# A change to a kernel

A Trainium2 kernel in Tile. Each change is traced through the code before it is run; then its result is given, and at the end why.

## The inputs

From the reference program:

~~~python
D_MODEL = 1024
BATCH = 1
SEQ = 512
DEPTH = 1
CHUNK = 64
Q_BLOCK = 128
GLA_HEADS = 4
GLA_DK = 64
GLA_DV = 128
GLA_LOWRANK = 16
GLA_TAU = 16.0
FOX_HEADS = 8
FOX_HD = 64
D_FF = 2816
CONV_W = 3
EPS = 1e-6
GLA_WIDTH = GLA_HEADS * GLA_DV
FOX_WIDTH = FOX_HEADS * FOX_HD
IN_SPLITS = (GLA_HEADS * GLA_DK, GLA_HEADS * GLA_DK, GLA_WIDTH, GLA_WIDTH, GLA_LOWRANK,
             FOX_WIDTH, FOX_WIDTH, FOX_WIDTH, FOX_HEADS, D_MODEL, D_MODEL)
IN_COLS = sum(IN_SPLITS)
IN_OFFSETS = tuple(int(v) for v in np.cumsum(IN_SPLITS)[:-1])
kernel_name = 'hybrid_gla_fox_convffn_block'
_drawn_inputs = setup_inputs
def setup_inputs(seed: int = 0) -> dict:
    key = jax.random.key(seed)
    ks = jax.random.split(key, 20)
    L = DEPTH
    nrm = jax.random.normal
    return {
        'x': nrm(ks[0], (BATCH, SEQ, D_MODEL), jnp.float32),
        'norm_mix_g': 1.0 + 0.02 * nrm(ks[1], (L, D_MODEL), jnp.float32),
        'w_in': nrm(ks[2], (L, D_MODEL, IN_COLS), jnp.float32) * D_MODEL ** -0.5,
        'gla_alpha_w2': nrm(ks[3], (L, GLA_LOWRANK, GLA_HEADS * GLA_DK), jnp.float32) * GLA_LOWRANK ** -0.5,
        'gla_alpha_b': 0.1 * nrm(ks[4], (L, GLA_HEADS * GLA_DK), jnp.float32),
        'gla_out_norm_g': 1.0 + 0.02 * nrm(ks[5], (L, GLA_WIDTH), jnp.float32),
        'fox_forget_b': 3.0 + nrm(ks[6], (L, FOX_HEADS), jnp.float32),
        'fox_q_norm_g': 1.0 + 0.02 * nrm(ks[7], (L, FOX_HD), jnp.float32),
        'fox_k_norm_g': 1.0 + 0.02 * nrm(ks[8], (L, FOX_HD), jnp.float32),
        'gate_b': 0.1 * nrm(ks[9], (L, 2, D_MODEL), jnp.float32),
        'w_gla_branch': nrm(ks[10], (L, GLA_WIDTH, D_MODEL), jnp.float32) * GLA_WIDTH ** -0.5,
        'w_fox_branch': nrm(ks[11], (L, FOX_WIDTH, D_MODEL), jnp.float32) * FOX_WIDTH ** -0.5,
        'w_out': nrm(ks[12], (L, D_MODEL, D_MODEL), jnp.float32) * D_MODEL ** -0.5,
        'norm_ffn_g': 1.0 + 0.02 * nrm(ks[13], (L, D_MODEL), jnp.float32),
        'w_up': nrm(ks[14], (L, D_MODEL, 2 * D_FF), jnp.float32) * D_MODEL ** -0.5,
        'conv_w': nrm(ks[15], (L, CONV_W, D_FF), jnp.float32) * CONV_W ** -0.5,
        'conv_b': 0.02 * nrm(ks[16], (L, D_FF), jnp.float32),
        'w_down': nrm(ks[17], (L, D_FF, D_MODEL), jnp.float32) * D_FF ** -0.5,
        'norm_final_g': 1.0 + 0.02 * nrm(ks[18], (D_MODEL,), jnp.float32),
    }
def setup_inputs(seed=0):
    import zlib
    import numpy as np
    out = dict(_drawn_inputs(seed))
    spreads = {}
    factors = {'norm_mix_g': 3.38,
     'gla_alpha_b': 3.805,
     'gla_out_norm_g': 8.0,
     'fox_q_norm_g': 8.0,
     'fox_k_norm_g': 8.0,
     'gate_b': 3.737,
     'norm_ffn_g': 11.284,
     'conv_b': 16.702,
     'norm_final_g': 8.444}
    for name, (base, spread) in spreads.items():
        noise = np.random.default_rng([zlib.crc32(name.encode()), seed]).standard_normal(out[name].shape)
        drawn = base * np.exp(spread * noise) if base else spread * noise
        out[name] = __import__('jax').numpy.asarray(drawn.astype(out[name].dtype))
    for name, factor in factors.items():
        out[name] = (out[name] * factor).astype(out[name].dtype)
    return out
~~~

## The kernel

This version passes the check below. Parts that the changes do not touch are left out, as marked.

~~~python
from contextlib import ExitStack
import concourse.bass as bass
import concourse.tile as tile
from concourse import mybir
from concourse._compat import with_exitstack
from concourse.masks import make_identity
F32 = mybir.dt.float32
F32R = mybir.dt.float32r
BF16 = mybir.dt.bfloat16
I32 = mybir.dt.int32
AF = mybir.ActivationFunctionType
ALU = mybir.AluOpType
AX = mybir.AxisListType
PSUM = bass.MemoryType.PSUM
P = 128
T = 512
NT = T // P
D = 1024
KD = D // P
DFF = 2816
NF = DFF // P
CH = 64
NC = T // CH
GH, GDK, GDV, GLR = 4, 64, 128, 16
FH, FD = 8, 64
EPS = 1e-6
TAU = 16.0
C_MIX, C_FFN, C_AB, C_OG, C_GB, C_CW, C_CB, C_FB, C_QG, C_KG = 0, 8, 16, 18, 22, 38, 104, 126, 127, 128
NPP = 129
H = T // 2
KB = NF // 2
NPB = (KB + 1) // 2
NTAIL = 5
NSPARE = 4
# ... lines 35 to 52 stand in the diff
NRAW = 2
NW = 3
NCL = 2
NSS = (NF - NCL) // 2
WIDE = range(1, NSS - 1)
PRELOADED = 2
# ... lines 59 to 75 stand in the diff
def hybrid_kernel(ctx: ExitStack, tc, xT, xt, wp, wu, wd, wf, wn, pp, aw2, fing, out):
    nc = tc.nc
    mm = nc.tensor.matmul
    cpool = ctx.enter_context(tc.tile_pool(name="cpool", bufs=1))
    wpool = ctx.enter_context(tc.tile_pool(name="wpool", bufs=1))
    banks_of = {}
    es_ps = []
    def psum(keep=0, **tags):
        while len(es_ps) > keep:
            es_ps.pop().close()
        for tag, bufs in tags.items():
            es_ps.append(ExitStack())
            banks_of[tag] = es_ps[-1].enter_context(
                tc.tile_pool(name="ps_" + tag, bufs=bufs, space=PSUM, reuse_waits="tile")
# ... lines 90 to 92 left out
    def pmm():
        return bank("mm")
# ... lines 95 to 100 left out
    dpool = ctx.enter_context(tc.tile_pool(name="dpool", bufs=1, space=bass.MemoryType.DRAM))
    wsum = [dpool.tile([P, KB * 512], F32, name=f"wsum{i}") for i in range(4)]
    b11, b12, b21, b22 = (wd[i] for i in range(4))
    down_blocks = [b11, wsum[0], wsum[1], b21, wsum[2], b22, wsum[3]]
    copies_at, adds_at = {}, {}
    def parts_at(at, found, todo):
        parts = [(i, b, slice(j * 1024, min((j + 1) * 1024, KB * 512))) for i, b in todo for j in range(NPB)]
# ... lines 108 to 128 stand in the diff
        nonlocal rotation
# ... lines 130 to 139 stand in the diff
                fresh(o11[HELD.index(c)])
    for p in OUT[1:]:
        for r in range(2):
            new, before, place = {
                2: (o21, None, "raw"), 3: (o22, None, "rawz"), 7: (o12, 3, None), 5: (o12, None, "zr"),
                6: (o22, 5, None), 4: (o21, 6, None),
            }[p]
            at_out[p, r] = len(recipes)
            recipes.append((new[r], at_out[before, r] if before else None, 1024, place))
    recipes += [(w, None, 1024, "raw" if i > 1 else "rawz") for i, w in enumerate(wps[n_out + 8 :])]
    steps = sorted((7 * g + at, g, p) for g in range(NSS) for p, at in SLOT.items())
    steps = [(g, p) for _, g, p in steps]
    NPLAIN = len(recipes)
    at_step = {}
    def place_of(g, b):
        return f"raw{2 * (g % 2) + (b + g // 2) % 2}"
    last_places = ["raw", place_of(NSS, 0), place_of(NSS, 1), "raw", place_of(NSS + 1, 0), place_of(NSS + 1, 1)]
    last_pieces = []
    for b in down_blocks:
        for i in range(NPB):
            m = min(1024, KB * 512 - i * 1024)
            last_pieces.append((b[:, i * 1024 : i * 1024 + m], None, m, last_places[len(last_pieces) % 6]))
    NP = len(recipes) + len(steps) + len(last_pieces)
    at_last = []
    for g, p in steps:
        u11, u12, u21, u22 = (wu[i][:, g * 1024 : (g + 1) * 1024] for i in range(4))
        new, before, place = {
            1: (u11, None, "raw"), 2: (u21, None, "raw"), 3: (u22, None, place_of(g, 1)), 7: (u12, 3, None),
            5: (u12, None, place_of(g, 0)), 6: (u22, 5, None), 4: (u21, 6, None),
        }[p]
        at_step[g, p] = len(recipes)
        recipes.append((new, at_step[g, before] if before else None, 1024, place))
        if g == NSS - 1 and p in EARLY:
            at_last.append(len(recipes))
            recipes.append(last_pieces[len(at_last) - 1])
    for r in last_pieces[len(at_last) :]:
        at_last.append(len(recipes))
        recipes.append(r)
    then = {}
# ... lines 179 to 192 stand in the diff
        if g + 1 < NSS:
            if g > 0:
                behind(at_step[g, 2], "sum", at_step[g + 1, 5], at_step[g + 1, 1])
            behind(at_step[g, 1], "load", at_step[g + 1, 1])
            behind(at_step[g, 2], "load", at_step[g + 1, 2])
        if g + 2 < NSS:
            behind(at_step[g, 7], "load", at_step[g + 2, 5])
            behind(at_step[g, 4], "load", at_step[g + 2, 3])
    behind(NPLAIN - 2, "load", at_step[0, 1])
    behind(NPLAIN - 1, "load", at_step[0, 2])
# ... lines 203 to 208 stand in the diff
    def load_raw(n):
        new, _, m, place = recipes[n]
        if n < KD:
            raws[n] = slabs[n]
        elif place in raw_pools:
            raws[n] = raw_pools[place].tile([P, 1024], F32, tag=place, name=place, bufs=NRAW)
        else:
            raws[n] = rawx_pool[0].tile([P, 1024], F32, tag=place, name="rawx")
        for c in (slice(0, WF // 2), slice(WF // 2, WF)) if n == 0 else (slice(0, m),):
            last_load[:] = [nc.sync.dma_start(raws[n][:, c], new[:, c])]
    def load_ahead(n):
        for i in range(n, min(NPLAIN, n + 2 * NRAW)):
            if i not in raws and recipes[i][1] is None:
                load_raw(i)
    def split_next():
# ... lines 224 to 226 left out
        raw, m = raws[n], recipes[n][2]
        if n in spare:
            hi, lo = spare[n]()
        else:
            hi = wpool.tile([P, 1024], F32R, tag="wh", name="wh", bufs=NW)
            lo = wpool.tile([P, 1024], F32R, tag="wl", name="wl", bufs=NW)
        if n < KD:
            if n > 0:
                copied[:] = [nc.scalar.copy(out=hi[:, :WF], in_=raw)]
                copied.append(nc.vector.tensor_sub(out=lo[:, :WF], in0=raw, in1=hi[:, :WF].bitcast(F32)))
# ... lines 237 to 267 left out
    def piece(ahead=NW):
        n = taken[0]
        taken[0] += 1
        split_to(n + ahead + sum(i in spare for i in range(n, n + ahead)))
        return splits[n]
    def mm3(ps, ah, al, bh, bl, start, stop, **k):
        mm(ps, lhsT=ah, rhs=bh, start=start, stop=False, **k)
        mm(ps, lhsT=ah, rhs=bl, start=False, stop=False, **k)
        mm(ps, lhsT=al, rhs=bh, start=False, stop=stop, **k)
    def feature_tile(ps, w, xh, xl, w0=0, nk=KD, m=P):
        wh, wl = w
# ... lines 279 to 281 left out
    def token_group(xh, xl, done, n_pieces=4, per=2, n_ax=0):
        banks = []
        last = n_pieces * per - 1
        for i in range(n_pieces):
            wh, wl = piece()
            for tt in range(NT):
                if i == 0:
                    banks.append(pax() if tt < n_ax else pmm())
                t = slice(tt * P, (tt + 1) * P)
                for j in range(per):
                    k = i * per + j
                    c = slice(j * 512, (j + 1) * 512)
                    mm3(banks[tt], xh[k][:, t], xl[k][:, t], wh[:, c], wl[:, c], k == 0, k == last)
                if k == last:
                    done(tt, banks[tt])
                yield
# ... lines 298 to 307 left out
        for _ in range(3):
# ... lines 309 to 312 left out
    for _ in range(NWARM):
# ... lines 314 to 317 left out
    ident = cpool.tile([P, P], F32, name="ident")
# ... lines 319 to 324 left out
    def col(c, rows=P):
        return ppt[:rows, c : c + 1]
# ... lines 327 to 337 left out
    rt = cpool.tile([P, NT], F32, name="rt")
    rb = cpool.tile([P, T], F32, name="rb")
    cpool.tile([P, 80], F32, name="padc")
    def rms_of_sum(s, dst_t, dst_b, pool, tag, between=lambda: None):
        ps = pax()
        for tt in range(NT):
# ... lines 344 to 348 left out
        ps = pax()
        for tt in range(NT):
# ... lines 351 to 354 left out
        nc.scalar.copy(out=dst_b, in_=ps)
        return last
    work = []
    def fill(n=1 << 30):
        while n > 0 and work:
            try:
                next(work[0])
                n -= 1
            except StopIteration:
                work.pop(0)
# ... lines 365 to 368 left out
    xh, xl = (
# ... lines 370 to 373 left out
    zpool = es_z.enter_context(tc.tile_pool(name="zpool", bufs=1, side="right"))
    ogr = [zpool.tile([P, T], F32, tag="og", name=f"ogr{h}", bufs=GH) for h in range(GH)]
    zpool.tile([P, 120], F32, name="padz")
    raw_pools["rawz"] = es_z.enter_context(tc.tile_pool(name="rawz", bufs=1, side="right"))
    es_q = ExitStack()
    qpool = es_q.enter_context(tc.tile_pool(name="qpool", bufs=1))
    qf = qpool.tile([P, NT, 512], F32, name="qf")
    kf = qpool.tile([P, NT, 512], F32, name="kf")
    vf = qpool.tile([P, NT, 512], F32, name="vf")
# ... lines 383 to 387 left out
    gpool = raw_pools["rawp"] = es_g.enter_context(tc.tile_pool(name="gpool", bufs=1))
# ... lines 389 to 398 left out
    def first_product(k, i):
        wh, wl = splits[k]
# ... lines 401 to 426 left out
    for k in range(KD):
# ... lines 428 to 441 left out
        else:
            sq = gpool.tile([P, T], F32, tag="sq", name="sq", bufs=2)
# ... lines 444 to 465 left out
    aw2s = gpool.tile([88, 2 * P], F32R, name="aw2s")
    nc.gpsimd.memset(aw2s.bitcast(F32), 0.0)
    nc.scalar.copy(out=aw2s[0:24], in_=aw2t)
    nc.scalar.copy(out=aw2s[64:88], in_=aw2t)
    nc.vector.tensor_sub(out=aw2s[32:56], in0=aw2t, in1=aw2s[0:24].bitcast(F32))
    gls = gpool.tile([88, T], F32R, name="gls")
    ready = nc.gpsimd.tensor_copy(out=tick, in_=xl[KD - 1][:, 0:1].bitcast(F32))
    with tc.issue_after(ready.ins):
        nc.gpsimd.memset(gls.bitcast(F32), 0.0)
    gqs = cpool.tile([P, 1], F32, name="gqs")
    with tc.issue_after(low.ins):
# ... lines 477 to 483 stand in the diff
    work += [token_group(xh, xl, put_v, n_ax=2)]
    rms_of_sum(ssum, rt, rb, cpool, "r1", between=lambda: last_first(range(4)))
    nc.vector.tensor_mul(out=fg, in0=fg, in1=rb[:24])
    nc.scalar.copy(out=gls[0:24], in_=fg)
    nc.scalar.copy(out=gls[32:56], in_=fg)
    nc.vector.tensor_sub(out=gls[64:88], in0=fg, in1=gls[0:24].bitcast(F32))
    kg = gpool.tile([P, 2, T], F32, tag="kg", name="kg")
    qg = gpool.tile([P, 2, T], F32, tag="qg", name="qg")
    for ps, dst in zip(first, (kg[:, 0, :], kg[:, 1, :], qg[:, 0, :], qg[:, 1, :])):
        nc.vector.tensor_mul(out=dst, in0=ps, in1=rb)
    fill(4)
    tz = gpool.tile([P, 2, T], F32, tag="tz", name="tz")
    mz = gpool.tile([P, 2, T], F32, tag="mz", name="mz")
    ft8, fm8 = (gpool.tile([P, T], F32, tag=tag, name=tag) for tag in ("ft", "fm"))
    ft, fm = ft8[:FH], fm8[:FH]
    for j in range(2):
        pz = pax()
        mm(pz, lhsT=aw2s[:, j * P : (j + 1) * P], rhs=gls, start=True, stop=True)
        nc.scalar.activation(out=tz[:, j, :], in_=pz, func=AF.Abs, bias=col(C_AB + j))
        nc.vector.tensor_scalar(
            out=mz[:, j, :], in0=pz, scalar1=col(C_AB + j), scalar2=0.0, op0=ALU.add, op1=ALU.min
        )
    nc.scalar.activation(out=ft, in_=fg[:FH], func=AF.Abs, bias=col(C_FB, FH))
    nc.vector.tensor_scalar(out=fm, in0=fg[:FH], scalar1=col(C_FB, FH), scalar2=0.0, op0=ALU.add, op1=ALU.min)
    nc.scalar.activation(out=tz, in_=tz, func=AF.Exp, scale=-1.0)
    nc.scalar.activation(out=ft, in_=ft, func=AF.Exp, scale=-1.0)
# ... lines 510 to 534 left out
    nc.vector.tensor_sub(out=mzc, in0=bzc[:, :, CH - 1 : CH].broadcast_to([P, 2 * NC, CH]), in1=bzc)
    nc.scalar.activation(out=e1, in_=bz, func=AF.Exp, scale=1.0 / TAU)
    nc.scalar.activation(out=e2, in_=bz, func=AF.Exp, scale=-1.0 / TAU)
    nc.scalar.activation(out=dec.unsqueeze(2), in_=bzc[:, :, CH - 1 : CH], func=AF.Exp, scale=1.0 / TAU)
    e3 = mz
    nc.scalar.activation(out=e3, in_=mz, func=AF.Exp, scale=1.0 / TAU)
    fill()
# ... lines 542 to 545 left out
    nc.vector.scalar_tensor_tensor(out=e1, in0=qg, scalar=GDK ** -0.5, in1=e1, op0=ALU.mult, op1=ALU.mult)
    qe = e1
    nrt = gpool.tile([P, NT], F32, name="nrt")
    nc.vector.tensor_scalar_mul(out=nrt, in0=rt, scalar1=-1.0)
    def squares(dst, ssq, tt):
        sq = gpool.tile([P, 512], F32, tag="fsq", name="fsq", bufs=1)
        nc.scalar.activation(out=sq, in_=dst[:, tt, :], func=AF.Square)
        nc.vector.tensor_reduce(
            out=ssq[:, tt, :], in_=sq.rearrange("p (h d) -> p h d", d=FD), axis=AX.X, op=ALU.add
        )
    def qk_norm(dst, ssq, tts):
        n = len(tts) * FH
        rq = gpool.tile([P, NT * FH], F32, tag="rq", name="rq", bufs=2)[:, :n]
        rsqrt_mean(rq, ssq[:, tts[0] : tts[-1] + 1].rearrange("p a b -> p (a b)"), n, 1.0 / FD, gpool, f"rq{n}")
        for i, tt in enumerate(tts):
            d3 = dst[:, tt, :].rearrange("p (h d) -> p h d", d=FD)
# ... lines 562 to 574 stand in the diff
    h11, h12, h21, h22 = (xin[j][:, :, i * H : (i + 1) * H] for i in range(2) for j in range(2))
    sources = {5: h22, 7: h21, 6: h11, 3: h12}
    pair_ops = {}
    def pair_sums(u, after):
        with tc.issue_after(after.ins):
# ... lines 580 to 582 left out
            else:
                for out, a, b in ((h11, h22, h11), (h12, h12, h11)):
                    nc.vector.scalar_tensor_tensor(
                        out=out, in0=a, scalar=-1.0, in1=b, op0=ALU.mult, op1=ALU.subtract
                    )
    lows_left = []
    def pair_split(p, after, tag, tag_low=None):
        hi = gpool.tile([P, K2, H], F32R, tag=tag, name="h" + tag)
        if tag_low is not None:
            lo = gpool.tile([P, K2, H], F32R, tag=tag_low, name="l" + tag_low)
        else:
            if not lows_left:
                lows = gpool.tile([P, K2, T], F32R, tag="x2", name="lx2")
                lows_left.extend(lows[:, :, i * H : (i + 1) * H] for i in range(2))
            lo = lows_left.pop()
        nc.scalar.copy(out=hi, in_=sources[p])
        with tc.issue_after(after.ins):
            nc.vector.tensor_sub(out=lo, in0=sources[p], in1=hi.bitcast(F32))
        pair_ops[p] = (hi, lo)
    def pair_operand(p, k, t):
        if p in pair_ops:
            return (a[:, k, t] for a in pair_ops[p])
# ... lines 605 to 612 stand in the diff
            new = p in (5, 1, 6)
            wh, wl = piece()
            for t2 in range(2):
                if r == 0 and new:
                    banks.setdefault(name, []).append(pmm())
                ps = banks[name][t2]
                t = slice(t2 * P, (t2 + 1) * P)
                for j in range(2):
                    c = slice(j * 512, (j + 1) * 512)
                    ah, al = pair_operand(p, 2 * r + j, t)
                    mm3(
                        ps, ah, al, wh[:, c], wl[:, c], new and r == j == 0, r == j == 1,
# ... lines 625 to 662 stand in the diff
        pt = pax()
# ... lines 664 to 670 stand in the diff
    for i in range(4):
        tag = ("ft", "fm", "sc2", "sc3")[i]
        sc = gpool.tile([P, 4, P], F32, tag=tag, name=tag)
        with tc.issue_after(ready.ins):
# ... lines 675 to 681 stand in the diff
            t = slice(tt * P, (tt + 1) * P)
            c = slice((2 * (tt % 2) + j) * P, (2 * (tt % 2) + j + 1) * P)
# ... lines 684 to 690 stand in the diff
        pair_sums(u, last_dve)
    pair_split(5, last_dve, "tz", "mz")
    pkv = [pax() for _ in range(NT)]
    def chunk_kv(c, j):
        i = 2 * (c // 2 % 2) + j
        return pkv[c // 4 * 2 + c % 2][:, i * GDV : (i + 1) * GDV]
    for tt in range(NT):
        for j in range(2):
            for par in range(2):
                for c in range(2 * tt, min(2 * tt + 2, NC - 1)):
                    r = slice(c % 2 * CH, (c % 2 + 1) * CH)
                    mm(
                        chunk_kv(c, j)[par * CH : (par + 1) * CH],
                        lhsT=kdt[r, tt, j, par * CH : (par + 1) * CH],
                        rhs=vg[r, tt, (2 * j + par) * GDV : (2 * j + par + 1) * GDV],
# ... lines 706 to 712 stand in the diff
                    last_dve = nc.vector.tensor_copy(out=prev[:, j, 1, :], in_=chunk_kv(c, j))
                else:
                    last_dve = nc.vector.scalar_tensor_tensor(
                        out=prev[:, j, c + 1, :], in0=prev[:, j, c, :], scalar=dec[:, j * NC + c : j * NC + c + 1],
                        in1=chunk_kv(c, j), op0=ALU.mult, op1=ALU.add,
# ... lines 718 to 738 stand in the diff
    quarters = [(t2, j, slice((2 * t2 + j) * GDV, (2 * t2 + j + 1) * GDV)) for t2 in range(2) for j in range(2)]
    for u in range(2):
        for par in range(2):
            for t2, j, c in quarters:
                h = 2 * j + par
                mm(
                    obs[u][par][:, c], lhsT=scs[2 * u + par][:, 2 * t2 + j, :],
                    rhs=vg[:, 2 * u + t2, h * GDV : (h + 1) * GDV],
                    start=(t2 == j == 0), stop=False, skip_group_check=True,
                )
    for u in range(2):
        for t2, j, c in quarters:
            for par in range(2):
                r = slice(par * CH, (par + 1) * CH)
                for cp in range(2):
                    ck = 2 * (2 * u + t2) + cp
                    mm(
                        obs[u][par][cp * CH : (cp + 1) * CH, c], lhsT=qe[r, j, ck * CH : (ck + 1) * CH],
                        rhs=prev[r, j, ck, :], start=False, stop=True, skip_group_check=True,
                    )
    for u in range(2):
        for par in range(2):
            for t2, j, c in quarters:
                junk = gpool.tile([P, GDV], F32, tag="gjunk", name="gjunk", bufs=2)
                nc.scalar.activation(
                    out=junk, in_=obs[u][par][:, c], func=AF.Square, accum_out=gssq[:, u, par, t2, j : j + 1]
                )
# ... lines 766 to 774 stand in the diff
    oth, otl = ([opool.tile([P, T], F32R, tag="ot", name=f"ot{c}{i}", bufs=2 * GH) for i in range(GH)] for c in "hl")
# ... lines 776 to 793 stand in the diff
        pk = bank("lg")
        for tt in range(NT):
            nc.tensor.transpose(pk[:, tt * P : (tt + 1) * P], kf[:, tt, pair * P : (pair + 1) * P], ident)
        kh, kl = (fpool.tile([P, T], F32R, tag=tag, name=tag, bufs=2) for tag in ("kh", "kl"))
        nc.scalar.copy(out=kh, in_=pk)
        nc.vector.tensor_sub(out=kl, in0=pk, in1=kh.bitcast(F32))
        qk[pair] = [kh, kl]
    def prepare_q(pair):
        pq = bank("lg")
        for tt in range(NT):
            nc.tensor.transpose(pq[:, tt * P : (tt + 1) * P], qf[:, tt, pair * P : (pair + 1) * P], ident)
        qh, ql = (fpool.tile([P, T], F32R, tag=tag, name=tag, bufs=2) for tag in ("qh", "ql"))
        nc.scalar.activation(out=qh, in_=pq, func=AF.Copy, scale=gqs)
        nc.vector.scalar_tensor_tensor(
            out=ql, in0=pq, scalar=gqs, in1=qh.bitcast(F32), op0=ALU.mult, op1=ALU.subtract
        )
        qk[pair] += [qh, ql]
    def prepare_v(h):
        hd = slice(h * FD, (h + 1) * FD)
        v2 = vs[h] = fpool.tile([P, NT, 2, FD], F32R, tag="v2", name="v2", bufs=2)
        nc.scalar.copy(out=v2[:, :, 0, :], in_=vf[:, :, hd])
        nc.vector.tensor_sub(out=v2[:, :, 1, :], in0=vf[:, :, hd], in1=v2[:, :, 0, :].bitcast(F32))
    last_copy = []
    probs, pts = {}, {}
    def logits(pair, qbs):
        kh, kl, qh, ql = qk[pair]
# ... lines 820 to 848 left out
    def transposed(h, qbs):
        pr = probs.pop((h, qbs))
        pt = bank("pt")
# ... lines 852 to 864 left out
    def values(h):
        v2 = vs[h]
# ... lines 867 to 885 left out
        nc.scalar.copy(out=ol, in_=po[other])
# ... lines 887 to 891 left out
        nc.scalar.copy(out=oth[pair], in_=o)
# ... lines 893 to 920 left out
    fill()
# ... lines 922 to 924 left out
    x2pool = ctx.enter_context(tc.tile_pool(name="x2pool", bufs=1, reuse_waits="tile"))
    held_place = x2pool.tile([P, 2 * KB * H], F32R, tag="act2", name="held")
    for r in range(2):
        spare[at_out[1, r]] = lambda r=r: tuple(
            held_place[:, (2 * r + i) * 1024 : (2 * r + i + 1) * 1024] for i in range(2)
        )
    x2d = dpool.tile([P, NT, D], F32, name="x2d")
    es_b = ExitStack()
    bpool = es_b.enter_context(tc.tile_pool(name="bpool", bufs=1, reuse_waits="tile"))
    ogh = [bpool.tile([P, T], F32R, name=f"ogh{i}") for i in range(GH)]
    ogl = []
    def operand(n, m=H, halves="hl"):
        ts = [bpool.tile([P, KD // 2, m], F32R, name=f"o{c}{n}") for c in halves]
        return [[t[:, k] for k in range(KD // 2)] for t in ts]
    o1, o7, o3, o65, o24 = operand(1), operand(7), operand(3), operand(65, T), operand(24, T, "h")
    o24.append([])
    oops = {1: (o1, 0), 7: (o7, 0), 3: (o3, 0), 6: (o65, 0), 5: (o65, H), 2: (o24, 0), 4: (o24, H)}
    def halve(o, k, src):
        nc.scalar.copy(out=o[0][k], in_=src)
        nc.vector.tensor_sub(out=o[1][k], in0=src, in1=o[0][k].bitcast(F32))
    def minus_sum(out, a, b):
        nc.vector.scalar_tensor_tensor(out=out, in0=a, scalar=-1.0, in1=b, op0=ALU.mult, op1=ALU.subtract)
# ... lines 947 to 971 stand in the diff
        pf = pmm()
        feature_tile(pf, w, oth, otl, w0=GH, nk=GH)
        z = zf[c]
        sigmoid(zg[c], zg[c], bias=col(C_GB + c))
        last_sigmoid = sigmoid(z, z, bias=col(C_GB + KD + c))
        nc.vector.tensor_mul(out=zg[c], in0=pg, in1=zg[c])
        nc.vector.tensor_mul(out=z, in0=pf, in1=z)
        if c < KD // 2:
            y = zg[c]
            nc.gpsimd.tensor_add(out=y, in0=z, in1=y)
            halve(o1, c, y[:, :H])
            s = bpool.tile([P, T], F32, tag="sg", name="s", bufs=2)[:, :H]
            nc.vector.tensor_sub(out=s, in0=y[:, :H], in1=y[:, H:])
            halve(o7, c, s)
        else:
            k = c - KD // 2
            nc.gpsimd.tensor_add(out=z, in0=z, in1=zg[c])
            y = zg[k]
# ... lines 990 to 992 left out
            s = bpool.tile([P, T], F32, tag="sg", name="s", bufs=2)[:, :H]
            minus_sum(s, z[:, :H], y[:, :H])
            halve(o3, k, s)
            o24[1].append(gtpool.tile([P, T], F32R, tag="zg", name=f"ol{c}", bufs=KD))
            halve(o24, k, z)
        if c in HELD:
            held.append(piece())
    x2 = [[opool.tile([P, T], F32, tag="ot", name="x2t", bufs=2 * GH) for _ in range(2)] for _ in range(NT)]
    for tt, j in ((2, 1), (3, 1), (0, 0), (1, 0), (2, 0), (3, 0), (0, 1), (1, 1)):
        nc.scalar.dma_start(x2[tt][j], xt[tt * P : (tt + 1) * P, j * T : (j + 1) * T])
    xs = x2pool.tile([P, 2 * KB * H], F32, tag="act2", name="xs")[:, : KD * T].rearrange("p (k t) -> p k t", t=T)
    x2h, x2l = xh, xl
    ssq = cpool.tile([P, NT, 2], F32, name="ssq")
    def out_product(p, accs, rs=(0, 1), first=True):
        (oh, ol), t0 = oops[p]
        for r in rs:
            wh, wl = held[r] if p == 1 else piece()
            for t2 in range(2):
                t = slice(t0 + t2 * P, t0 + (t2 + 1) * P)
                for j in range(2):
                    k = 2 * r + j
                    c = slice(j * 512, (j + 1) * 512)
                    mm3(
                        accs[t2], oh[k][:, t], ol[k][:, t], wh[:, c], wl[:, c], first and k == 0, k == KD // 2 - 1,
                        skip_group_check=not first,
                    )
    def finish_block(i, j, accs, op):
# ... lines 1020 to 1026 stand in the diff
        for k in ks:
            nc.scalar.copy(out=x2h[k][:, t], in_=xs[:, k, t])
            nc.vector.tensor_sub(out=x2l[k][:, t], in0=xs[:, k, t], in1=x2h[k][:, t].bitcast(F32))
    def transpose_half(i):
        t = slice(i * H, (i + 1) * H)
        for k in range(0, KD // 2, 2):
            pt = pax()
            for a in range(2):
                for t2 in range(2):
                    nc.tensor.transpose(
                        pt[:, (2 * a + t2) * P : (2 * a + t2 + 1) * P], x2[2 * i + t2][0][:, (k + a) * P : (k + a + 1) * P],
                        ident,
                    )
            for a in range(2):
                nc.scalar.activation(
                    out=xs[:, k + a, t], in_=pt[:, a * H : (a + 1) * H], func=AF.Copy, scale=col(C_FFN + k + a)
                )
            x2k = [x[:, : 4 * T].rearrange("p (k t) -> p k t", t=T)[:, k : k + 2, t] for x in xab]
            nc.scalar.copy(out=x2k[0], in_=xs[:, k : k + 2, t])
            nc.vector.tensor_sub(out=x2k[1], in0=xs[:, k : k + 2, t], in1=x2k[0].bitcast(F32))
    later_banks = []
    def transpose_later(i):
        for k in range(KD // 2, KD):
            if i == 0:
                later_banks.append(pax())
            pt = later_banks[k - KD // 2]
# ... lines 1053 to 1060 left out
        for t2 in range(2):
# ... lines 1062 to 1066 left out
    for t2 in range(2):
        ox.append(bpool.tile([P, T], F32, tag="sg", name="ox", bufs=2))
        nc.scalar.copy(out=ox[t2], in_=accy[t2])
    accz = [pmm(), pmm()]
    out_product(5, accz)
    for t2 in range(2):
# ... lines 1073 to 1104 left out
    npool = ctx.enter_context(tc.tile_pool(name="npool", bufs=1, reuse_waits="tile"))
# ... lines 1106 to 1118 left out
    KH = KD // 2
# ... lines 1120 to 1125 left out
    def split_x(p, src, after=None):
# ... lines 1127 to 1163 left out
        nc.scalar.copy(out=ops[i][0][:, k], in_=src[:, k])
# ... lines 1165 to 1190 left out
    def plain_gelus():
        t0 = npool.tile([P, 2, T], F32, tag="t0", name="t0")
# ... lines 1193 to 1210 left out
    def up_product(ps, p, first):
        wh, wl = piece()
# ... lines 1213 to 1220 left out
    def wide_product(ps, p, first):
        wh, wl = piece()
        cols = [(i, k, slice((i * KH + k) * P, (i * KH + k + 1) * P)) for i in range(2) for k in range(KH)]
# ... lines 1224 to 1230 left out
    def joint(g, ps, out=None, tag="joint3"):
        if out is None or g in WIDE:
# ... lines 1233 to 1242 left out
    def down(ps, p, piece_no, ws, t2, c0=0, n=512, first=True):
        t = slice(t2 * P, (t2 + 1) * P)
        wh, wl = ws
# ... lines 1246 to 1261 left out
        for t2 in range(2):
# ... lines 1263 to 1269 left out
    for n, (g, p) in enumerate(steps):
# ... lines 1271 to 1283 left out
        ps = st[name]
# ... lines 1285 to 1301 left out
        elif p == 7:
            minus_sum(ap[:, :, H + 2 : T + 2], halves(ps), st[5])
            t0 = st["t0"] = npool.tile([P, 2, T], F32, tag="t0", name="t0")
            for i in range(2):
                convolve(f + i, i, t0)
        elif p == 4:
            t0 = st["t0"]
# ... lines 1309 to 1318 left out
        for j, k, _ in parts_of(f):
# ... lines 1320 to 1329 left out
    places = []
    def place():
# ... lines 1332 to 1336 left out
    def residual(ps, tt, c0, n, end=False, op=nc.vector.tensor_add):
# ... lines 1338 to 1340 left out
        junk = npool.tile([P, 2, T], F32, tag="t0", name="t0")[:, 0]
# ... lines 1342 to 1348 left out
        if tt in sums:
# ... lines 1350 to 1366 left out
    def end_rsqrt(y, ps, tt):
        junk = npool.tile([P, 2, T], F32, tag="t0", name="t0")[:, 0]
# ... lines 1369 to 1378 left out
    def store(tt, ps=None):
# ... lines 1380 to 1389 left out
    def add(ps, t2, i, j, op=nc.vector.tensor_sub, c=slice(0, 512)):
# ... lines 1391 to 1400 left out
    left = range(len(EARLY), NPB)
# ... lines 1402 to 1405 left out
    for t2 in range(2):
# ... lines 1407 to 1409 left out
    for t2 in range(2):
        add(acc2[t2], t2, 1, 1)
    product(2, acc1, first=False)
    for t2 in range(2):
# ... lines 1414 to 1417 left out
    for t2 in range(2):
        residual(acc3[t2], t2, 0, 512)
    product(4, acc1, first=False)
    for t2 in range(2):
        residual(acc1[t2], 2 + t2, 512, 512, op=nc.vector.tensor_sub)
    product(5, acc2, first=False)
    for t2 in range(2):
        residual(acc2[t2], t2, 512, 512, op=nc.vector.tensor_sub)
        store(t2)
    end = pmm()
# ... lines 1428 to 1430 left out
    for i in range(NPB - NTAIL):
        ws = piece()
        for t2 in range(2):
            for ps, c0, n in groups[t2]:
                down(ps, 6, i, ws, t2, c0, n, first=False)
    last = [piece() for _ in range(NTAIL)]
    for t2 in range(2):
        for ps, c0, n in groups[t2]:
            for i, ws in enumerate(last):
                down(ps, 6, NPB - NTAIL + i, ws, t2, c0, n, first=False)
            if ps is not end:
                residual(ps[:, c0 : c0 + n], 2 + t2, c0, n, end=(t2 == 1))
        store(2 + t2, end[:, ends] if t2 == 1 else None)
OFF = dict(gq=0, gk=256, gv=512, gr=1024, glr=1536, fq=1552, fk=2064, fv=2576, ff=3088, gg=3096, gf=4120)
def _layout(inputs):
    import numpy as np
    a = {k: np.asarray(v) for k, v in inputs.items()}
    w_in = a["w_in"][0]
    def by_feature(w, c):
        return w[:, c * P : (c + 1) * P].reshape(-1, P, P).transpose(1, 0, 2).reshape(P, -1)
    def by_token(w, i):
        return w[i * 256 : (i + 1) * 256].reshape(2, P, 512).transpose(1, 0, 2).reshape(P, 1024)
# ... lines 1453 to 1467 stand in the diff
    for j in range(2):
        ps += [by_token(a["w_out"][0][:, j * 512 : (j + 1) * 512], i) for i in range(4)]
    for f in range(NCL):
        ps += [by_feature(a["w_up"][0], f), by_feature(a["w_up"][0], NF + f)]
    w_up = a["w_up"][0].reshape(2, KD // 2, P, 2, NF, P)[:, :, :, ::-1, NCL:].reshape(2, KD // 2, P, 2, NSS, 2, P)
# ... lines 1473 to 1475 left out
    wf[:, :, 0:256] = cols("gk", 256).reshape(KD, P, 256)
    wf[:, :, 256:512] = cols("gq", 256).reshape(KD, P, 256)
    wn = np.zeros((P, KD, WN), np.float32)
    wn[:, :, :FH] = cols("ff", FH).reshape(KD, P, FH).transpose(1, 0, 2)
    wn[:, :, FH : FH + GLR] = cols("glr", GLR).reshape(KD, P, GLR).transpose(1, 0, 2)
    aw2 = np.zeros((FH + GLR, 2 * P), np.float32)
    aw2[FH:] = a["gla_alpha_w2"][0]
# ... lines 1483 to 1489 left out
    column(C_OG, a["gla_out_norm_g"])
# ... lines 1491 to 1493 left out
    pp[:FH, C_FB] = a["fox_forget_b"][0]
# ... lines 1495 to 1525 left out
~~~

## The check

Each version is built for the chip and then run in the instruction-level simulator with its race detector on. The run must end, and the outputs must be finite and agree with the reference within bounds. A version can fail by a data race, a semaphore race, a deadlock, NaN or inf, wrong values, a read of memory that it has not written, or a refusal by the build. The simulator fills memory that was never written with NaN and refuses most reads of bytes that still belong to an earlier tile. Tile gives a tile its slot at its first write; tiles of one tag take their slots in the order in which the code first writes them, while other ready work may be reordered; a deadlock over slots is found when the kernel is built.

## Change 1, to the kernel above

~~~diff
--- before.py
+++ after.py
@@ -35,18 +35,18 @@
 QBS = ((0, 1), (2,), (3,))
 FRONT = (4, 4)
 RUNS = (
-    (6, "k1", 2, "t0", 6, "t1"),
-    (7, "t2", 4, "v0", 3, "t3"),
-    (6, "k2", 2, "t4", 6, "t5"),
-    (6, "v1", 1, "t6", 3, "k3", 4, "t7"),
-    (7, "t8", 4, "v2", 3, "t9"),
-    (8, "t10", 6, "t11", 4, "v3"),
+    (6, "k1", 2, "t0", 5, "t1"),
+    (7, "t2", 3, "v0", 3, "t3"),
+    (6, "k2", 2, "t4", 5, "t5"),
+    (6, "v1", 1, "t6", 3, "k3", 3, "t7"),
+    (7, "t8", 3, "v2", 3, "t9"),
+    (8, "t10", 5, "t11", 2, "v3"),
 )
 FIRST = (
     ((0, 0), (1, 0), (0, 2), (1, 2), (2, 0), (3, 0), (0, 1), (1, 1), (2, 1), (3, 1), (2, 2), (3, 2)),
     tuple((i, j) for j in range(3) for i in range(4)),
 )
-GAHEAD = 2
+NEARLY = 4
 NWARM = 10
 WF = 4 * P
 WN = 32
@@ -59,17 +59,13 @@
 SUMS_AT = 6
 SLOT = {1: -1, 5: 0, 2: 2, 3: 4, 6: 5, 7: 8, 4: 10}
 EARLY = (6, 7)
-COPY_AT = [10 + i for i in range(24)]
-ADD_AT = [32 + i if i < 10 else 42 + (i - 10) * 20 // 14 for i in range(24)]
+COPY_AT = [8 + i * 2 // 3 for i in range(18)] + [44 + 2 * i for i in range(6)]
+ADD_AT = [44 + i for i in range(12)] + [56 + i * 3 // 2 for i in range(6)]
+LATE_ADDS = 6
 OUT = (1, 5, 2, 3, 6, 7, 4)
 HELD = (3, 4)
-OSUM = (1, 3)
+OSUM = (4, 5)
 PAIR = ((5, 0), (5, 1), (1, 0), (1, 1), (3, 0), (3, 1), (6, 0), (6, 1), (2, 0), (7, 0), (7, 1), (2, 1), (4, 0), (4, 1))
-def c_of_piece(i):
-    order = []
-    for c in range(-GAHEAD, KD):
-        order += ([None] if c + GAHEAD < KD else []) + ([c] if c >= 0 else [])
-    return order[i] if i >= 0 else None
 def wp_pieces(wp):
     return [wp[i] for i in range(wp.shape[0])]
 @with_exitstack
@@ -108,21 +104,26 @@
         for n, part in zip(at, parts):
             found.setdefault(n, []).append(part)
     parts_at(COPY_AT, copies_at, ((0, b12), (2, b22), (1, b22), (3, b21)))
-    parts_at(ADD_AT, adds_at, ((0, b11), (2, b12), (1, wsum[0]), (3, wsum[1])))
+    parts_at(ADD_AT, adds_at, ((0, b11), (2, b12), (1, wsum[0])))
     recipes = [(wf[n], None, WF, None) for n in range(KD)]
     wps = wp_pieces(wp)
     recipes += [(w, None, 1024, "raw" if i < 2 else "rawz") for i, w in enumerate(wps[:8])]
-    at_pair = {}
-    for p, r in PAIR:
-        k11, k21, k12, k22 = (wps[i + r] for i in (12, 14, 8, 10))
-        new, before, place = {
-            1: (k11, None, "rawz"), 2: (k21, None, "rawz"), 3: (k22, None, "rawp"), 7: (k12, 3, None),
-            5: (k12, None, "raw"), 6: (k22, 5, None), 4: (k21, 6, None),
-        }[p]
-        at_pair[p, r] = len(recipes)
-        recipes.append((new, at_pair[before, r] if before else None, 1024, place))
+    def pair_recipes(a, b, places):
+        at = {}
+        for p, r in PAIR:
+            k11, k21, k12, k22 = (wps[i + r] for i in (a, a + 2, b, b + 2))
+            new, before, place = {
+                1: (k11, None, places[0]), 2: (k21, None, places[0]), 3: (k22, None, places[1]), 7: (k12, 3, None),
+                5: (k12, None, places[2]), 6: (k22, 5, None), 4: (k21, 6, None),
+            }[p]
+            at[p, r] = len(recipes)
+            recipes.append((new, at[before, r] if before else None, 1024, place))
+        return at
+    at_kv = pair_recipes(16, 12, ("rawz", "rawp", "raw"))
+    at_qr = pair_recipes(20, 8, ("rawz", "raw", "rawp"))
     at_out = {}
-    n_out = 16 + GH + 3 * KD
+    n_gate = 24
+    n_out = n_gate + 3 * KD - NEARLY
     o11, o21, o12, o22 = (wps[n_out + 2 * i : n_out + 2 * i + 2] for i in range(4))
     rotation = 0
     def fresh(w):
@@ -130,10 +131,10 @@
         recipes.append((w, None, 1024, "raw" if rotation % 4 > 1 else "rawz"))
         rotation += 1
     at_branch = {}
-    for i, w in enumerate(wps[16:n_out]):
+    for i, w in enumerate(wps[n_gate:n_out]):
         fresh(w)
-        c = c_of_piece(i - GH - KD)
-        if c is not None:
+        c = i - (2 * KD - NEARLY)
+        if c >= 0:
             at_branch[c] = len(recipes) - 1
             if c in HELD:
                 at_out[1, HELD.index(c)] = len(recipes)
@@ -179,14 +180,17 @@
     def behind(n, *what):
         then.setdefault(n, []).append(what)
     for r in range(2):
-        behind(KD + 1, "load", at_pair[5, r])
-        behind(KD + 3 + r, "sum", at_pair[5, r], at_pair[1, r])
-        for p, q in ((5, 6), (3, 7), (6, 4)):
-            behind(at_pair[p, r], "add", at_pair[q, r])
+        behind(KD + 1, "load", at_kv[5, r])
+        behind(KD + 3 + r, "sum", at_kv[5, r], at_kv[1, r])
+        behind(at_kv[7, r], "load", at_qr[5, r])
+        behind(at_kv[2, 1] + r, "sum", at_qr[5, r], at_qr[1, r])
+        for at in (at_kv, at_qr):
+            for p, q in ((5, 6), (3, 7), (6, 4)):
+                behind(at[p, r], "add", at[q, r])
         for p, q in ((5, 6), (3, 7), (6, 4)):
             behind(at_out[p, r], "add", at_out[q, r])
-        behind(at_branch[OSUM[0] + r], "load", at_out[5, r])
-        behind(at_branch[OSUM[1] + r], "sum", at_out[5, r], at_out[1, r])
+        behind(at_branch[OSUM[0] + 2 * r], "load", at_out[5, r])
+        behind(at_branch[OSUM[1] + 2 * r], "sum", at_out[5, r], at_out[1, r])
     for g in range(NSS):
         for p, q in ((5, 6), (3, 7), (6, 4)):
             behind(at_step[g, p], "add", at_step[g, q])
@@ -203,6 +207,7 @@
     freed = [at_step[NSS - g, p] for g, p in ((1, 1), (2, 7), (2, 4), (1, 2), (1, 7), (1, 4))] + at_last
     for n, i in zip(freed, at_last):
         behind(n, "load", i)
+    parts_at([at_last[1 + i] for i in range(LATE_ADDS)], adds_at, ((3, wsum[1]),))
     raws, splits, taken, first_copy, after_first, copied, last_load = {}, [], [0], [], [], [], []
     spare, last_split = {}, []
     rawx_pool, raw_pools = [], {"raw": wpool}
@@ -477,7 +482,8 @@
         nc.vector.scalar_tensor_tensor(
             out=gqs, in0=col(C_QG), scalar=FD ** -0.5, in1=col(C_KG), op0=ALU.mult, op1=ALU.mult
         )
-    vg = gpool.tile([P, NT, 512], F32, name="vg")
+    vg = gpool.tile([P, NT, 512], F32, tag="vg", name="vg")
+    early = dpool.tile([P, NEARLY, T], F32, name="early")
     last_v = []
     def put_v(tt, ps):
         last_v[:] = [nc.scalar.activation(out=vg[:, tt, :], in_=ps, func=AF.Copy, scale=rt[:, tt : tt + 1])]
@@ -562,13 +568,20 @@
             nc.vector.tensor_mul(
                 out=d3, in0=d3, in1=rq[:, i * FH : (i + 1) * FH].unsqueeze(2).broadcast_to([P, FH, FD])
             )
-    def fox_q():
-        ssq = gpool.tile([P, NT, FH], F32, name="qssq")
-        def done(tt, ps):
-            nc.scalar.activation(out=qf[:, tt, :], in_=ps, func=AF.Copy, scale=rt[:, tt : tt + 1])
-            squares(qf, ssq, tt)
-        yield from token_group(xh, xl, done)
-        qk_norm(qf, ssq, range(NT))
+    def gate_tile(put):
+        ps = pmm()
+        wh, wl = piece()
+        for k in range(KD):
+            c = slice(k * P, (k + 1) * P)
+            mm3(ps, wh[:, c], wl[:, c], xh[k], xl[k], k == 0, k == KD - 1)
+            yield
+        put(ps)
+    def put_early(i):
+        def put(ps):
+            z = gpool.tile([P, T], F32, tag="sq", name="early", bufs=2)
+            nc.vector.tensor_mul(out=z, in0=ps, in1=rb)
+            nc.sync.dma_start(early[:, i], z)
+        return put
     for k in range(KD):
         with tc.issue_after(last_v[0].ins):
             nc.scalar.activation(out=xrs[k], in_=xrs[k], func=AF.Copy, scale=col(C_MIX + k))
@@ -605,8 +618,7 @@
         i, j = {1: (0, 0), 2: (0, 1), 4: (1, 1)}[p]
         t = slice(i * H + t.start, i * H + t.stop)
         return xh[j * K2 + k][:, t], xl[j * K2 + k][:, t]
-    def fox_kv():
-        ssq = gpool.tile([P, NT, FH], F32, name="kssq")
+    def pair_stage(ssq, left, right, final=lambda tt: None):
         banks = {}
         for p, r in PAIR:
             name = {5: "z", 3: "z", 1: "x", 2: "x", 6: "y", 7: "y", 4: "y"}[p]
@@ -625,38 +637,41 @@
                         skip_group_check=not new,
                     )
                 if r == 1:
-                    pair_done(p, t2, ps, ssq)
+                    pair_done(p, t2, ps, ssq, left, right, final)
                 yield
-    def pair_done(p, t2, ps, ssq):
+    def pair_done(p, t2, ps, ssq, left, right, final):
         def scaled(out, tt):
             nc.scalar.activation(out=out, in_=ps, func=AF.Copy, scale=rt[:, tt : tt + 1])
         def minus(tt):
             nc.vector.scalar_tensor_tensor(
-                out=kf[:, tt], in0=ps, scalar=nrt[:, tt : tt + 1], in1=kf[:, tt], op0=ALU.mult, op1=ALU.subtract
+                out=left[:, tt], in0=ps, scalar=nrt[:, tt : tt + 1], in1=left[:, tt], op0=ALU.mult, op1=ALU.subtract
             )
-            squares(kf, ssq, tt)
+            squares(left, ssq, tt)
             if t2 == 1:
-                qk_norm(kf, ssq, range(tt - 1, tt + 1))
+                qk_norm(left, ssq, range(tt - 1, tt + 1))
         if p == 5:
-            scaled(kf[:, 2 + t2], 2 + t2)
+            scaled(left[:, 2 + t2], 2 + t2)
         elif p == 1:
-            nc.scalar.copy(out=vf[:, 2 + t2], in_=ps)
+            nc.scalar.copy(out=right[:, 2 + t2], in_=ps)
         elif p == 3:
-            scaled(kf[:, t2], t2)
+            scaled(left[:, t2], t2)
         elif p == 6:
-            nc.vector.tensor_add(out=ps, in0=ps, in1=vf[:, 2 + t2])
+            nc.vector.tensor_add(out=ps, in0=ps, in1=right[:, 2 + t2])
             minus(t2)
         elif p == 2:
-            scaled(vf[:, t2], t2)
+            scaled(right[:, t2], t2)
+            final(t2)
         elif p == 7:
             minus(2 + t2)
         else:
-            scaled(vf[:, 2 + t2], 2 + t2)
+            scaled(right[:, 2 + t2], 2 + t2)
+            final(2 + t2)
     for qb in range(NT):
         for h in range(2):
             load_cb(h, qb)
-    work += [fox_q(), fox_kv()]
-    fill(4)
+    qssq, kssq = (gpool.tile([P, NT, FH], F32, name=f"{c}ssq") for c in "qk")
+    work += [gate_tile(put_early(i)) for i in range(NEARLY)] + [pair_stage(kssq, kf, vf)]
+    fill(8)
     gpool.tile([P, 72], F32, name="padg")
     kdt = gpool.tile([P, NT, 2, P], F32, name="kdt")
     for j in range(2):
@@ -664,7 +679,7 @@
         for tt in range(NT):
             nc.tensor.transpose(pt[:, tt * P : (tt + 1) * P], kd[:, j, tt * P : (tt + 1) * P], ident)
         nc.scalar.copy(out=kdt[:, :, j, :], in_=pt.rearrange("p (t c) -> p t c", c=P))
-    prev = gpool.tile([P, 2, NC, GDV], F32, name="prev")
+    prev = gpool.tile([P, 2, NC, GDV], F32, tag="prev", name="prev")
     with tc.issue_after(ready.ins):
         nc.gpsimd.memset(prev[:, :, 0, :], 0.0)
     scs = []
@@ -675,7 +690,7 @@
             nc.gpsimd.memset(sc, 0.0)
         scs.append(sc)
     gmi = gmask.bitcast(I32).unsqueeze(1).broadcast_to([P, 4, P])
-    fill(2)
+    fill(4)
     psc = [pax() for _ in range(4)]
     for tt in range(NT):
         for j in range(2):
@@ -684,7 +699,7 @@
             for par in range(2):
                 r = slice(par * CH, (par + 1) * CH)
                 mm(psc[tt // 2 * 2 + par][:, c], lhsT=ke[r, j, t], rhs=qe[r, j, t], start=True, stop=True)
-    fill(4)
+    fill(8)
     for sc, ps in zip(scs, psc):
         last_dve = nc.vector.copy_predicated(sc, gmi, ps.rearrange("p (a l) -> p a l", l=P))
     for u in range(2):
@@ -706,7 +721,7 @@
                         start=True, stop=True,
                     )
     for tt in range(NT):
-        fill(2)
+        fill(4 if tt < NT - 1 else 2)
         for c in range(2 * tt, min(2 * tt + 2, NC - 1)):
             for j in range(2):
                 if c == 0:
@@ -718,21 +733,25 @@
                     )
         if tt < NT - 1:
             pair_split((3, 6, 7)[tt], last_dve, ("qg", "kg", "fgs")[tt], ("e2", None, None)[tt])
-    def normalise(u, obs):
+    def silu(tt):
+        sg = gpool.tile([P, 512], F32, tag="sq", name="sg", bufs=2)
+        nc.scalar.activation(out=sg, in_=gz[:, tt], func=AF.Sigmoid)
+        nc.gpsimd.tensor_mul(out=sg, in0=gz[:, tt], in1=sg)
+        nc.vector.tensor_mul(out=ons[:, tt], in0=ons[:, tt], in1=sg)
+    def transpose_heads(u):
         for par in range(2):
-            on = gpool.tile([P, 4, GDV], F32, tag="sq", name="on", bufs=2)
-            nc.vector.tensor_mul(
-                out=on, in0=obs[par].rearrange("p (a v) -> p a v", v=GDV),
-                in1=rg[:, u * 8 + par * 4 : u * 8 + par * 4 + 4].unsqueeze(2).broadcast_to([P, 4, GDV]),
-            )
-            fill(4)
             pt = pax()
-            for a in range(4):
-                nc.tensor.transpose(pt[:, a * P : (a + 1) * P], on[:, a, :], ident)
+            for t2 in range(2):
+                for j in range(2):
+                    a, h = 2 * t2 + j, 2 * j + par
+                    nc.tensor.transpose(
+                        pt[:, a * P : (a + 1) * P], ons[:, 2 * u + t2, h * GDV : (h + 1) * GDV], ident
+                    )
             for j in range(2):
-                nc.scalar.copy(
-                    out=ogr[2 * j + par][:, 2 * u * P : 2 * (u + 1) * P].rearrange("p (t l) -> p t l", l=P),
-                    in_=pt.rearrange("p (t j l) -> p t j l", j=2, l=P)[:, :, j, :],
+                h = 2 * j + par
+                nc.scalar.activation(
+                    out=ogr[h][:, 2 * u * P : 2 * (u + 1) * P].rearrange("p (t l) -> p t l", l=P),
+                    in_=pt.rearrange("p (t j l) -> p t j l", j=2, l=P)[:, :, j, :], func=AF.Copy, scale=col(C_OG + h),
                 )
     gssq = gpool.tile([P, 2, 2, 2, 2], F32, name="gssq")
     obs = [[pax(), pax()] for _ in range(2)]
@@ -766,9 +785,20 @@
         fill(4)
     rg = gpool.tile([P, 16], F32, name="rg")
     rsqrt_mean(rg, gssq.rearrange("p u a b c -> p (u a b c)"), 16, 1.0 / GDV, gpool, "rg")
+    ons = gpool.tile([P, NT, 512], F32, tag="prev", name="ons")
     for u in range(2):
-        normalise(u, obs[u])
+        for par in range(2):
+            g = u * 8 + par * 4
+            nc.vector.tensor_mul(
+                out=ons[:, 2 * u : 2 * u + 2].rearrange("p t (j e v) -> p t j e v", e=2, v=GDV)[:, :, :, par],
+                in0=obs[u][par].rearrange("p (t j v) -> p t j v", j=2, v=GDV),
+                in1=rg[:, g : g + 4].rearrange("p (t j) -> p t j", j=2).unsqueeze(3).broadcast_to([P, 2, 2, GDV]),
+            )
+    gz = gpool.tile([P, NT, 512], F32, tag="vg", name="gz")
+    work += [pair_stage(qssq, qf, gz, silu)]
     fill()
+    for u in range(2):
+        transpose_heads(u)
     es_g.close()
     es_f = ExitStack()
     opool = es_z.enter_context(tc.tile_pool(name="opool", bufs=1, side="right", reuse_waits="tile"))
@@ -776,18 +806,14 @@
     fpool = es_f.enter_context(tc.tile_pool(name="fpool", bufs=1, reuse_waits="tile"))
     gtpool = es_z.enter_context(tc.tile_pool(name="gtpool", bufs=1, side="right", reuse_waits="tile"))
     zrs = [gtpool.tile([P, 2 * T], F32, tag="zr", name="zr", bufs=2) for _ in range(GH // 2)]
-    zr = [zrs[i // 2][:, i % 2 * T : (i % 2 + 1) * T] for i in range(GH)]
     raw_pools["zr"] = gtpool
-    zg = [gtpool.tile([P, T], F32, tag="zg", name=f"zg{i}", bufs=KD) for i in range(KD)]
-    def gate_tile(z):
-        ps = pmm()
-        wh, wl = piece()
-        for k in range(KD):
-            c = slice(k * P, (k + 1) * P)
-            mm3(ps, wh[:, c], wl[:, c], xh[k], xl[k], k == 0, k == KD - 1)
-            yield
-        nc.vector.tensor_mul(out=z, in0=ps, in1=rb)
-    gates = [gate_tile(z) for z in zr + zg]
+    zs = [gtpool.tile([P, T], F32, tag="zg", name=f"zg{i}", bufs=KD) for i in range(KD)]
+    zg = {NEARLY + i: zs[i] for i in range(4)}
+    zf = {i: zrs[i // 2][:, i % 2 * T : (i % 2 + 1) * T] for i in range(4)}
+    zf.update({4 + i: zs[4 + i] for i in range(4)})
+    def put_in(z):
+        return lambda ps: nc.vector.tensor_mul(out=z, in0=ps, in1=rb)
+    gates = [gate_tile(put_in(z)) for z in [zg[c] for c in range(NEARLY, KD)] + [zf[c] for c in range(KD)]]
     psum(mm=2, lg=4, pt=2)
     qk, vs = {}, {}
     def prepare_k(pair):
@@ -947,25 +973,17 @@
     def sigmoid(z, out, **k):
         with tc.issue_after(last_copy[0].ins):
             return nc.scalar.activation(out=out, in_=z, func=AF.Sigmoid, **k)
+    for i in range(NEARLY):
+        zg[i] = bpool.tile([P, T], F32, tag="zd", name="zd", bufs=NEARLY)
+        nc.sync.dma_start(zg[i], early[:, i])
     for h in range(GH):
-        sg = bpool.tile([P, T], F32, tag="sg", name="sg", bufs=2)
-        sigmoid(zr[h], sg)
-        nc.gpsimd.tensor_mul(out=zr[h], in0=zr[h], in1=sg)
-        nc.vector.scalar_tensor_tensor(
-            out=zr[h], in0=ogr[h], scalar=col(C_OG + h), in1=zr[h], op0=ALU.mult, op1=ALU.mult
+        nc.scalar.copy(out=ogh[h], in_=ogr[h])
+        ogl.append(
+            zpool.tile([P, T], F32R, tag="og", name=f"ogl{h}", bufs=GH) if h else held_place[:, 4 * 1024 : 4 * 1024 + T]
         )
-        nc.scalar.copy(out=ogh[h], in_=zr[h])
-        ogl.append(zpool.tile([P, T], F32R, tag="og", name=f"ogl{h}", bufs=GH))
-        nc.vector.tensor_sub(out=ogl[h], in0=zr[h], in1=ogh[h].bitcast(F32))
-    zf = {}
+        nc.vector.tensor_sub(out=ogl[h], in0=ogr[h], in1=ogh[h].bitcast(F32))
     held = []
-    for c in range(-GAHEAD, KD):
-        if c + GAHEAD < KD:
-            zf[c + GAHEAD] = bpool.tile([P, T], F32, tag="zf", name="zf", bufs=GAHEAD + 1)
-            for _ in gate_tile(zf[c + GAHEAD]):
-                pass
-        if c < 0:
-            continue
+    for c in range(KD):
         w = piece()
         pg = pmm()
         feature_tile(pg, w, ogh, ogl, nk=GH)
@@ -1020,7 +1038,7 @@
         for t2 in range(2):
             x = x2[2 * i + t2][j]
             op(out=x, in0=x, in1=accs[t2])
-            junk = bpool.tile([P, T], F32, tag="zf", name="junk", bufs=GAHEAD + 1)
+            junk = bpool.tile([P, T], F32, tag="zd", name="junk", bufs=NEARLY)
             nc.scalar.activation(out=junk, in_=x, func=AF.Square, accum_out=ssq[:, 2 * i + t2, j : j + 1])
             nc.scalar.dma_start(x2d[:, 2 * i + t2, j * T : (j + 1) * T], x)
     def x2_halves(ks, t):
@@ -1453,15 +1471,13 @@
     def cols(name, n):
         return w_in[:, OFF[name] : OFF[name] + n]
     ps = []
-    for name in ("gv", "fq", "fk", "fv"):
+    gg, gf = ([by_feature(cols(name, D), c) for c in range(KD)] for name in ("gg", "gf"))
+    for name in ("gv", "fq", "fk", "fv", "gr"):
         ps += [by_token(cols(name, 512), i) for i in range(4)]
-    ps += [by_feature(cols("gr", 512), c) for c in range(GH)]
-    ps += [by_feature(cols("gg", D), c) for c in range(KD)]
-    for c in range(-GAHEAD, KD):
-        if c + GAHEAD < KD:
-            ps.append(by_feature(cols("gf", D), c + GAHEAD))
-        if c < 0:
-            continue
+        if name == "gv":
+            ps += gg[:NEARLY]
+    ps += gg[NEARLY:] + gf
+    for c in range(KD):
         ps.append(
             np.concatenate([by_feature(a["w_gla_branch"][0], c), by_feature(a["w_fox_branch"][0], c)], axis=1)
         )
~~~

### Trace

1. The hunks in order.
 - Constants: `RUNS` counts, `NEARLY = 4` for `GAHEAD`, `COPY_AT`/`ADD_AT`, `LATE_ADDS`, `OSUM`; `c_of_piece` removed.
 - Recipes: `pair_recipes` called twice (`at_kv`, `at_qr`), with `n_gate`, `n_out` and `at_branch` indices.
 - `then`: load, sum and add hooks for both pair stages and for `at_out[5]`.
 - Late adds to `wsum[3]`.
 - Tag "vg" and DRAM tile `early`.
 - `fox_q` replaced by `gate_tile`/`put_early` (tag "sq").
 - `pair_stage` takes `left`, `right`, `final`.
 - `fill` counts; tag "prev"; `silu`, `transpose_heads`, `ons`, `gz`.
 - Gates put in "zr" and "zg" tiles.
 - bpool tag "zd" (4 slots); `ogl[0]` in `held_place`; the branch loop.
 - `junk` moves to "zd".
 - `_layout` order.

2. Do the weights arrive in consumption order? The layout gives gv 0..3, gg[:4] 4..7, fq 8..11, fk 12..15, fv 16..19, gr 20..23, gg[4:] and gf 24..35, branches 36..43. `n_out` = 24+24-4 = 44, so the out blocks start at 44. `c = i - 12`: i=12 is wps 36, c=0; i=19 is c=7. `pair_recipes(16, 12)` takes fv as `a` and fk as `b`, matching `pair_stage(kssq, kf, vf)`. `(20, 8)` takes gr and fq, matching `pair_stage(qssq, qf, gz, silu)`. Consumption is put_v (4), early gates (4), kv, qr, twelve gates, branches. The orders agree.

3. Raw slots. kv recipes are 16..29 and qr 30..43. In kv, 5→6→4 holds both "raw" slots to 28/29 and 3→7 holds both "rawp" slots to 25/26. In qr, 5 goes to "rawp", loaded behind `at_kv[7, r]` = 25, 26, when those are free. Sums run behind 27 and 28, before the splits of 30 and 31. Recipes 34 and 35 go to "raw" through `load_ahead(n)` at n≥31, after 28 and 29. "rawz" runs 18, 19, 24, 27, 32, 33, 38, 41, then fresh 44, 45, whose window opens at 41 and 42. Fresh 46 and 47 use "raw", free after 39 and 40. The bodies of "sum" and "add" are left out; their index relations hold.

4. Could `pair_stage` reach a product before its operand exists (a KeyError at `{1: (0, 0), 2: (0, 1), 4: (1, 1)}[p]`)? Four gate tiles make 32 yields. `fill(8)`, `fill(4)`, `fill(8)` give 20, then `pair_split(5)`. The loop adds 4, 4, 4 = 32, with splits 3, 6, 7 after each. The final `fill(2)` gives the first two kv steps, product 5, already split. Closed. For the second stage, `pair_ops` tiles sit in tz, mz, qg, kg, fgs, e2 and x2; the new tiles use prev, vg and sq, so none is displaced.

5. PSUM. In `PAIR` order z (5,3), x (1,2), y (6,7,4): at most two pairs of banks are live, as in the one kv stage; the two stages run one after the other from `work`. `obs` holds four `pax` banks until `ons` is written; `transpose_heads` asks for `pax` afterwards. Nothing overlaps.

6. `ons` takes the slot of `prev` (2*8*128 = 2048 words; 4*512 = 2048), after the last read in `rhs=prev[r, j, ck, :]`. `gz` takes the slot of `vg`, last read by the `scs` matmuls, traced earlier. The new multiply reads one PSUM tensor and one SBUF operand, both shaped [P,2,2,128] like out; one PSUM input is legal. Head h = 2j+par matches `(j e v)` with e=par, and `rg` index u*8+par*4+2*t2+j matches `gssq`.

7. Values of the gate. `silu(tt)` runs from `final`, after `scaled(right...)` has applied `rt`. For p=1 the unscaled product is copied to `right[:, 2+t2]`, p=6 reads it, and p=4 replaces it. The swap of normalisation, gate and gain is only a product reordered: `ons` holds normalised times silu, then `scale=col(C_OG + h)` is applied after the transpose, when partitions are v. All of `ons` is complete, since `fill()` precedes `transpose_heads`. GpSimd in `silu` touches only SBUF, as the Trainium skill requires.

8. `early`: `put_early` multiplies by `rb`, written by `rms_of_sum` before any early gate is filled (`work` holds `token_group` first; the gates join later). The DMA writes `early[:, i]` [P,T]; bpool reads the same slice. It is one tracked DRAM tile, so read follows write. The Trainium skill says that a DMA reading another's output needs its semaphore; Tile's dependency on the tile supplies it. The generator's `put` for tile 3 runs on the resume in the later `fill(2)`, well before.

9. Tag "zg": `zs[0..3]` = zg[4..7], `zs[4..7]` = zf[4..7]. c=7: `zs[3]` has likewise had its last read before ol7 is written. No cycle over slots.

10. Tag "zr" now holds zf[0..3]; can `at_out[5, 0]` be loaded too early? Branch recipes are 56, 57, 58, 59, held 60, 61, held 62, 63, 64, 65. Branch 4 (61) is split from piece 58 at c=2, after zf[0], zf[1] were read at c=0 and 1. Branch 6 (64) is split by piece 60, taken at the end of c=3, after zf[3] was read. Sums sit at 63 and 65, before 66 and 67. The load waits only on earlier work.

11. `ogl`: `ogl[1]` needs a free "og" slot; ogr[0] is last read by `ogl[0]`'s subtraction, which writes `held_place` columns 4096..4607 of 5632. The spare halves end at 4096, so they are disjoint. `ogl[3]` takes ogr[2]. `xs` follows the last reader of "act2". Closed; putting `ogl[0]` in "og" instead would have waited on itself.

12. "zd": zg[0..3] are last read at c=4..7 as `y = zg[k]`; `junk` comes afterwards. The pool grows by one [P,T] F32, 2 KiB per partition. The total in that phase cannot be formed, since xh/xl, cpool and neighbours are left out. The space remains a small unknown.

13. Down sums. COPY_AT has 18+6 = 24 entries for 4*6 parts; ADD_AT has 18 for 3*6. `wsum[0]` adds at 44..49, `wsum[1] += wsum[0]` at 56..63, so after. `wsum[3]` copies end at 54; its adds are at `at_last[1..6]`. Block `wsum[3]` is last_pieces 36..41, loaded behind `at_last[30..35]`, after the adds. Whether the left-out consumer of `adds_at` serves indices past NPLAIN is unseen; earlier adds all stayed below 82.

14. Forecast: no step ends in a fault. The riskiest new access is the reuse of "zr" by `at_out[5, r]`, closed by `behind(at_branch[OSUM[0] + 2 * r], "load", at_out[5, r])` lying after the reads of zf[0] and zf[1] for r=0, and of zf[2] and zf[3] for r=1. Residual doubts are the 2 KiB in bpool and the late-add hook. The version is expected to pass.

Verdict before the run: it passes the check (chance of passing: 77 in 100).

### Result

The version passed the check.

## Why change 1 passed

A near version deadlocked:

~~~text
DeadlockException: Deadlock detected!
Tile zr_3053 (needed by I-3054, InstDMACopy from kernel.py::223) is waiting for a slot of tag 'zr' (without tag= or offset=, a tile's tag is its name) of pool 'gtpool' (bufs=2); all of that tag's slots are held by zr_1693, zr_1694.
Tile ogl0_2944 (needed by I-2945, InstTensorTensor from kernel.py::982) is waiting for a slot of tag 'og' of pool 'zpool' (bufs=4); all of that tag's slots are held by ogr0_115, ogr1_116, ogr2_117, ogr3_118.
[cut]
~~~

From that version to this one:

~~~diff
--- before.py
+++ after.py
@@ -979,5 +979,7 @@
     for h in range(GH):
         nc.scalar.copy(out=ogh[h], in_=ogr[h])
-        ogl.append(zpool.tile([P, T], F32R, tag="og", name=f"ogl{h}", bufs=GH))
+        ogl.append(
+            zpool.tile([P, T], F32R, tag="og", name=f"ogl{h}", bufs=GH) if h else held_place[:, 4 * 1024 : 4 * 1024 + T]
+        )
         nc.vector.tensor_sub(out=ogl[h], in0=ogr[h], in1=ogh[h].bitcast(F32))
     held = []
~~~

The place that could most easily break is the split of the GLA output. Before the change the low half was `nc.vector.tensor_sub(out=ogl[h], in0=zr[h], ...)`, and `ogr[h]` had its last read in the `scalar_tensor_tensor` before it, so `ogl[0]` could take `ogr[0]`'s "og" slot. Now the subtraction has `in0=ogr[h]`: the first write of `ogl[h]` is itself the last read of `ogr[h]`. With `bufs=GH` = 4 and four live `ogr` tiles, `ogl[0]` cannot get a slot until its own instruction has run.

The near version did just that. Its message says that `ogl0`, needed by an `InstTensorTensor`, waits for tag 'og', held by `ogr0` to `ogr3`. The 'zr' wait of an `InstDMACopy` is likely downstream: the `zf` reads that free those slots come in the branch loop, which needs `ogl`.

The line `if h else held_place[:, 4 * 1024 : 4 * 1024 + T]` gives `ogl[0]` columns 4096 to 4607 of the 5632 in `held_place`, past the two spare pairs, which end at 4096. After that `ogl[1]` takes `ogr[0]`'s slot, and so on to `ogl[3]` in `ogr[2]`'s. The rule comes from the code and the message.

On a chip. No chip run of this version is shown, and a pass in the simulator leaves that open.

The trace in hindsight. Step 11 decided it: it named the self-wait that the near version's message reports, and the line that avoids it. Recounted: branches at wps 36 to 43, 32 gate yields against fills of 20 plus 12, branch recipes 56 to 65 with held 60 and 62, `wsum[3]` copies ending at 54, NPLAIN 82. Among the steps resting on left-out lines: 3 (the bodies of "sum" and "add"), 10 (how far `split_to` runs), 12 (the space total) and 13 (the consumer of `adds_at`). The pass settles, for the build and the simulator, the space doubt of step 12 and the late-add doubt of step 13.

To carry over. When a change makes an instruction's output share a fully held tag with its own input, check that a slot is free without that instruction having run. If none is, the first of such a chain can be given a place of its own, disjoint from what else lives there.
